# A change to a kernel

A Trainium2 kernel in Tile. Each change is traced through the code before it is run; then its result is given, and at the end why.

## The inputs

From the reference program:

~~~python
D_MODEL = 1024
BATCH = 1
SEQ = 256
DEPTH = 2
FOX_HEADS = 8
FOX_HEAD_DIM = 64
FOX_WIDTH = FOX_HEADS * FOX_HEAD_DIM
MLA_HEADS = 8
MLA_NOPE_DIM = 64
MLA_ROPE_DIM = 32
MLA_V_DIM = 64
MLA_WIDTH = MLA_HEADS * MLA_V_DIM
D_MIX = FOX_WIDTH + MLA_WIDTH
Q_LORA_RANK = 256
KV_LORA_RANK = 128
ROPE_THETA = 10000.0
IN_WIDTH = 3 * FOX_WIDTH + FOX_HEADS + Q_LORA_RANK + KV_LORA_RANK + MLA_ROPE_DIM
Q_BLOCK = 128
N_GROUPS = 8
EXPERTS_PER_GROUP = 4
N_EXPERTS = N_GROUPS * EXPERTS_PER_GROUP
TOP_K_IN_GROUP = 2
D_EXPERT = 256
EXPERT_BLOCK = 128
NORM_EPS = 1e-6
MIX_WIDTH = D_MODEL // 2
RET_HEAD_DIM = 128
RET_HEADS = MIX_WIDTH // RET_HEAD_DIM
RET_CHUNK = 128
ROPE_BASE = 10000.0
RWKV_HEAD_DIM = 64
RWKV_HEADS = MIX_WIDTH // RWKV_HEAD_DIM
DECAY_LORA = 64
AAA_LORA = 64
GATE_LORA = 128
CONV_WIDTH = 3
N_BRANCHES = 3
RET_COLS = 4 * MIX_WIDTH
RWKV_COLS = 3 * MIX_WIDTH + DECAY_LORA + AAA_LORA + GATE_LORA
CONV_COLS = 3 * MIX_WIDTH
N_GROUPS_2 = 4
TOP_K = 2
def setup_inputs(seed=0):
    out = dict(first_inputs(seed))
    for name, value in second_inputs(seed + 1).items():
        if name != "x":
            out[name + "_2"] = value
    return out
def setup_inputs(seed=0):
    import zlib
    import numpy as np
    out = dict(_drawn_inputs(seed))
    spreads = {}
    factors = {'q_norm': 2.889,
     'norm1_g_2': 3.206,
     'norm2_g_2': 3.994,
     'final_norm_g_2': 8.601,
     'b_ada_2': 2.672,
     'b_gate_2': 8.0,
     'ret_gn_g_2': 8.0,
     'rwkv_k_k_2': 17.804,
     'rwkv_gn_g_2': 29.979,
     'b_router_group_2': 22.755,
     'b_router_expert_2': 7.081}
    for name, (base, spread) in spreads.items():
        noise = np.random.default_rng([zlib.crc32(name.encode()), seed]).standard_normal(out[name].shape)
        drawn = base * np.exp(spread * noise) if base else spread * noise
        out[name] = __import__('jax').numpy.asarray(drawn.astype(out[name].dtype))
    for name, factor in factors.items():
        out[name] = (out[name] * factor).astype(out[name].dtype)
    return out
~~~

## The kernel

This version passes the check below. Parts that the changes do not touch are left out, as marked.

~~~python
import math
from contextlib import ExitStack, contextmanager, nullcontext
import numpy as np
import concourse.bass as bass
import concourse.tile as tile
from concourse import mybir
from concourse.bass import ds
F32 = mybir.dt.float32
BF = mybir.dt.bfloat16
F32R = mybir.dt.float32r
I32 = mybir.dt.int32
AF = mybir.ActivationFunctionType
OP = mybir.AluOpType
# ... lines 14 to 34 left out
P2, NP2 = _cols([("norm1", 8), ("norm2", 8), ("mu", 14)])
M2, NM2 = _cols([("b_gate", 24), ("ret_gn", 4), ("w0", 4),
                 ("a0", 4), ("k_k", 4), ("k_a", 4), ("r_k", 4), ("gn", 4), ("conv", 12), ("router", 8 * 36),
# ... lines 38 to 40 left out
C2, NC2 = _cols([("msn", 128), ("msk", 128), ("msl", 64), ("b1t", 64), ("b1l", 64), ("eye", 64), ("lev", 320),
                 ("sel2", 2), ("blk1", 128)])
# ... lines 43 to 56 left out
def consts2():
# ... lines 58 to 61 left out
    return fill(C2, NC2, dict(msn=np.concatenate([r < c, -1.0 * (r <= c)], 1), msk=np.concatenate([r < c, r <= c], 1),
                              msl=c < r, b1t=(r % 2 == 0) & (c == r + 1), b1l=(r % 2 == 1) & (c == r - 1), eye=r == c,
                              lev=np.concatenate(lev, 1), sel2=blk[:, ::64], blk1=blk))
# ... lines 65 to 99 left out
    def tile(self, shape, dt=F32, name=None):
        n, size = int(np.prod(shape[1:])), 2 if dt == BF else 1
        v = self.block[:shape[0], self.used:self.used + -(-n // size)]
        self.used += -(-n // size)
        if dt == BF:
            v = v.bitcast(BF)[:, :n]
        names = "abc"[:len(shape) - 1]
        return v.rearrange(f"p ({' '.join(names)}) -> p {' '.join(names)}", **dict(zip(names, shape[1:])))
class Stream:
# ... lines 109 to 111 left out
        self.pools, self.live, self.held = {}, {}, []
# ... lines 113 to 117 left out
    def pump(self):
        while self.next < len(self.seq):
            rings, parts = self.seq[self.next]
            ring = next((r for r in rings if r in self.pools and self.live[r] < self.pools[r][1]), None)
            if ring is None:
                return
            t = self.pools[ring][0].tile([128, 4096], F32, tag="w" + ring, name="w" + ring)
            for dst, src in parts:
                with self.tc.issue_after(self.last.ins) if self.last is not None else nullcontext():
                    self.last = self.engine.dma_start(dst(t), src)
# ... lines 128 to 135 left out
    def done(self, n=1):
        for _ in range(n):
# ... lines 138 to 140 left out
class Kernel:
# ... lines 142 to 146 left out
        self.offset = {}
# ... lines 148 to 179 left out
    def split(self, pool, src, shape, tags=("wh", "wl"), pool_every=0):
# ... lines 181 to 184 left out
        with self.after_norm():
            nc.scalar.copy(hv, src)
# ... lines 187 to 192 left out
        mm = self.nc.tensor.matmul
        mm(p, lhsT=lhs[0], rhs=rhs[0], start=first, stop=False)
        mm(p, lhsT=lhs[0], rhs=rhs[1], start=False, stop=False)
        self.last_mm = mm(p, lhsT=lhs[1], rhs=rhs[0], start=False, stop=last)
    def warm(self, p, n):
        rhs = self.ident_bf[:, None, :].to_broadcast([128, p.shape[1] // 128, 128])
        for _ in range(n):
# ... lines 200 to 214 left out
    def tok_units(self, pool, psum, w, n, x):
        ps = [psum.tile([128, n], F32, name="ptok", tag="mm") for _ in range(2)]
        for kk in range(4):
            ws = self.split(pool, w[:, 2 * kk:2 * kk + 2, :n], (2, 512)) if n == 512 else self.split_n(pool, w, kk, n)
            for j in range(2):
                k = 2 * kk + j
# ... lines 221 to 223 left out
            if kk < 3:
                yield
        return ps
    def split_n(self, pool, w, kk, n):
        nc = self.nc
        hi = pool.tile([128, 2, 512], F32R, name="wh", tag="wh", bufs=self.wbufs)
        lo = pool.tile([128, 2, 512], F32R, name="wl", tag="wl", bufs=self.wbufs)
        src = w[:, 2 * kk:2 * kk + 2, :n]
        with self.after_norm():
            nc.scalar.copy(hi[:, :, :n], src)
            nc.vector.tensor_tensor(lo[:, :, :n], src, hi[:, :, :n].bitcast(F32), op=OP.subtract)
        return hi, lo
    def split_slot(self, flat, src):
        nc = self.nc
        hi, lo = (flat(n, F32R).rearrange("p (c s) -> p c s", c=4) for n in ("xh", "xl"))
        nc.scalar.copy(hi, src)
        nc.vector.tensor_tensor(lo, src, hi.bitcast(F32), op=OP.subtract)
        return [(hi[:, c], lo[:, c]) for c in range(4)]
    def out_proj(self, pool, psum, work, mg, gate_row, part, tag="t5", bufs=4):
        for c in range(2):
            w = self.st.get().rearrange("p (k c) -> p k c", k=8)
            units = self.tok_units(pool, psum, w, 512, mg)
            for kk in range(3):
                next(units)
                if c and kk == 1:
# ... lines 249 to 275 left out
    def route_start(self, sb, psum, tag, wr, npart, bufs=1):
        self.rt = dict(wr=wr, n=wr.shape[2], ss=sb.tile([128, npart, 2], F32, name="rss"), part=0, npart=npart,
                       lt=psum.tile([128, 2, wr.shape[2]], F32, name="lt", tag=tag, bufs=bufs))
    def route_part(self, psum, tag, bufs, xT, junk, k0, nk):
# ... lines 280 to 284 left out
        for kk in range(0, nk, 2):
            p = psum.tile([128, 2, 2, 128], F32, name="pT", tag=tag, bufs=bufs)
            for i in range(2):
                for t in range(2):
                    k = k0 + kk + i
                    nc.tensor.transpose(p[:, i, t], self.H[:, t, 128 * k:128 * k + 128], self.ident)
            dst = xT[:, 256 * kk:256 * kk + 512]
            if kk % 4 == 0:
                nc.vector.tensor_copy(dst, p.rearrange("p i t s -> p (i t s)"))
            else:
                nc.scalar.copy(dst, p.rearrange("p i t s -> p (i t s)"))
            for i in range(2):
                for t in range(2):
                    k, o = k0 + kk + i, 256 * (kk + i) + 128 * t
                    self.last_lt = nc.tensor.matmul(rt["lt"][:, t], lhsT=xT[:, o:o + 128], rhs=rt["wr"][:, k], start=k == 0 and t == 0,
                                     stop=k == 7, skip_group_check=True)
    def route_end(self, sb, row):
# ... lines 302 to 306 left out
        L = self.logits[:, :, :rt["n"]]
        nc.vector.tensor_tensor(L, rt["lt"], self.rstd[:, :, None].to_broadcast([128, 2, rt["n"]]), op=OP.mult)
        if row is not None:
            nc.vector.tensor_tensor(L, L, row[:, None, :].to_broadcast([128, 2, rt["n"]]), op=OP.add)
    def normed(self, sb, work, psum, flat, hold, gain, shift=None):
        nc = self.nc
        scaled = [flat("scaled"), flat("scaled")]
        r = self.row_rstd(sb, scaled)
        for c in range(2):
            cc = slice(512 * c, 512 * c + 512)
            nc.scalar.activation(scaled[0][:, cc], self.H[:, 0, cc], AF.Copy, scale=r[:, 0:1])
            self.norm_diag = nc.vector.tensor_scalar(scaled[1][:, cc], self.H[:, 1, cc], r[:, 1:2], None, op0=OP.mult)
        hs = hold.tile([128, 4, 4, 256], F32R, name="hT", tag="w" + self.hold)
        self.warm(psum[0].tile([128, 512], F32, name="pwarm", tag="mm"), 10)
        hi, lo = (hs[:, 0], hs[:, 2]), (hs[:, 1], hs[:, 3])
        out = []
        for kk in range(4):
            p = psum[kk % len(psum)].tile([128, 2, 2, 128], F32, name="pT", tag="mm")
            for i in range(2):
                for t in range(2):
                    k = 2 * kk + i
                    nc.tensor.transpose(p[:, i, t], scaled[t][:, 128 * k:128 * k + 128], self.ident)
            for i in range(2):
                k = 2 * kk + i
                h, l = hi[k // 4][:, k % 4], lo[k // 4][:, k % 4]
                src, g = p[:, i].rearrange("p t s -> p (t s)"), gain[:, k:k + 1]
                if shift is None:
                    self.norm_act = nc.scalar.activation(h, src, AF.Copy, scale=g)
                    self.norm_dve = nc.vector.scalar_tensor_tensor(l, src, g, h.bitcast(F32), op0=OP.mult, op1=OP.subtract)
# ... lines 336 to 342 stand in the diff
                        nc.vector.tensor_scalar(f, src, g, b, op0=OP.mult, op1=OP.add)
                    nc.vector.tensor_tensor(l, f, h.bitcast(F32), op=OP.subtract)
                out.append((h, l))
        return out
    def hold_slots(self, rings, n):
        for _ in range(n):
            self.st.add(rings, [])
    def add_moe_loads(self, blk, l, rings):
        gu, dn = self.a[f"gu{blk}_{l}"], self.a[f"dn{blk}_{l}"]
        whole = lambda t: t
        if blk == 1:
            for p in range(NE // 2):
                if p == MID[blk]:
                    self.hold_slots(rings, 2)
                if p == NE // 2 - 1:
                    rings = rings.replace("b", "")
                for ab in range(2):
                    w = 1024 if p == NE // 2 - 1 and ab else 4096
                    self.st.add(rings, [(lambda t, o=o, w=w: t[:, o:o + w], gu[2 * p + ab, :, o:o + w])
                                        for o in range(0, 4096, w)])
                cut = 2 if p == NE // 2 - 1 else 1
                self.st.add(rings, [(lambda t, o=o, w=w: t[:, o:o + w], dn[e, :, i * w:(i + 1) * w])
                                    for w in [2048 // cut] for a, e in enumerate((2 * p, 2 * p + 1)) for i in range(cut)
                                    for o in [2048 * a + i * w]])
        else:
            for e in range(NE):
                if e == MID[blk]:
                    self.hold_slots(rings, 3)
                if e == NE - 1:
# ... lines 372 to 384 left out
        self.offset[name] = o
# ... lines 386 to 392 left out
    def rotary_tables(self, work, blk, name, n, out):
# ... lines 394 to 399 left out
        ang = work.tile([128, 2, n], F32, name="ang", tag="t5", bufs=3)
        for t in range(2):
            nc.vector.tensor_scalar(ang[:, t], inv[:, o:o + n], pf[:, t:t + 1], None, op0=OP.mult)
        k = work.tile([128, 2, n], F32, name="turns", tag="t5", bufs=3)
# ... lines 404 to 415 left out
    def rotate(self, pool, dst, x1, x2, cos, sin, shape, tag, bufs):
# ... lines 417 to 421 left out
        for d, u, v, op in ((dst[0], x1, x2, OP.subtract), (dst[1], x2, x1, OP.add)):
# ... lines 423 to 426 left out
    def add_mixer2_loads(self, l, rings):
        self.add_tiles(f"wm2_{l}", [n for _, _, n in mixer2_tiles()], rings)
# ... lines 429 to 436 left out
    def ada(self, sc, z, bias, mod, work, psum):
# ... lines 438 to 447 left out
        part = work.tile([128, 512], F32, name="adapart", tag="t5", bufs=3)
        nc.scalar.copy(part, pa)
# ... lines 450 to 454 left out
    def row_of(self, psum, dst, col, tag="mm"):
        nc = self.nc
        for c in range(2):
# ... lines 458 to 462 left out
            nc.scalar.copy(dst[:, 512 * c:512 * c + 512], p.rearrange("p a b -> p (a b)"))
    def mixer2(self, l, prm, mod, cs, nslot, hold, spare, spare_ring, late_ring, gs2, row):
        nc, tc = self.nc, self.tc
        norm1, mu = (prm[:, P2[n][0]:sum(P2[n])] for n in ("norm1", "mu"))
        cos, sin = cs
        with ExitStack() as ctx:
# ... lines 469 to 471 left out
            sb = ctx.enter_context(tc.tile_pool(name="m2", bufs=1, reuse_waits="tile"))
            work = ctx.enter_context(tc.tile_pool(name="m2w", bufs=2, reuse_waits="tile"))
            psum = ctx.enter_context(tc.tile_pool(name="m2p", bufs=4, space=PSUM, reuse_waits="tile"))
            flat = lambda name, dt=F32, tag="s": (eslots if tag == "s" else slots).tile([128, 1024], dt, name=name, tag=tag,
                                                                                        bufs=nslot[tag])
            dflat = lambda name, dt=F32: flat(name, dt, "d")
            feat = lambda name, tag="s": flat(name, F32, tag).rearrange("p (c s) -> p c s", c=4)
            tokm = lambda name, tag="s": flat(name, F32, tag).rearrange("p (t d) -> p t d", t=2)
            t5 = lambda shape, name: work.tile(shape, F32, name=name, tag="t5", bufs=3)
            ch = lambda shape, name: psum.tile(shape, F32, name=name, tag="ch", bufs=2)
            par = sb.tile([128, NM2], F32, name="par")
            nc.scalar.dma_start(par, self.a["mix2"][l])
            pv = lambda name: par[:, M2[name][0]:M2[name][0] + M2[name][1]]
            xa, xb = (spare.tile([128, 4096], F32, name=n, tag="w" + spare_ring) for n in ("xa", "xb"))
            carve = Carve(xa).tile
            xslot = lambda i: xb[:, 1024 * i:1024 * i + 1024]
            xfeat = lambda i: xslot(i).rearrange("p (c s) -> p c s", c=4)
            cst = carve([128, NC2])
            nc.scalar.dma_start(cst, self.a["c2"])
            cv = lambda name: cst[:, C2[name][0]:C2[name][0] + C2[name][1]]
            smask = carve([128, 256])
            nc.gpsimd.memset(smask, 1.0)
            nc.gpsimd.memset(smask.rearrange("p (c s) -> p c s", s=64)[:, :, 0:1], 0.0)
            mu1 = sb.tile([128, 14], F32, name="mu1")
            nc.vector.tensor_scalar(mu1, mu, -1.0, 1.0, op0=OP.mult, op1=OP.add)
            gs = sb.tile([128, 8], F32, name="gs")
            nc.vector.scalar_tensor_tensor(gs, mod[:, 8:16], 1.0, norm1, op0=OP.add, op1=OP.mult)
            hT = self.normed(sb, work, [psum], flat, hold, gs, mod[:, 0:8])
            def next_w(n=512, k=8):
# ... lines 501 to 513 stand in the diff
                nc.vector.tensor_reduce(m, xv, axis=AX.X, op=OP.add)
                nc.vector.tensor_scalar(m, m, 1.0 / hd, None, op0=OP.mult)
                nc.vector.tensor_tensor(xv, xv, m[:, :, :, None].to_broadcast([128, 2, nh, hd]), op=OP.subtract)
                sq = tokm("hsq", tag)
                nc.scalar.activation(sq, x, AF.Square)
                va = work.tile([128, 2, nh], F32, name="hv", tag=f"hv{nh}")
                nc.vector.tensor_reduce(va, sq.rearrange("p t (h d) -> p t h d", h=nh), axis=AX.X, op=OP.add)
                nc.vector.tensor_scalar(va, va, 1.0 / hd, eps, op0=OP.mult, op1=OP.add)
                r = work.tile([128, 2, nh], F32, name="hr", tag=f"hr{nh}")
                self.rsqrt(work, r.rearrange("p t h -> p (t h)"), va.rearrange("p t h -> p (t h)"), 2 * nh)
                nc.vector.tensor_tensor(xv, xv, r[:, :, :, None].to_broadcast([128, 2, nh, hd]), op=OP.mult)
            mg = [feat("mg", "d"), feat("mg", "d")]
            def gates(br):
                gt = [feat("gt", "d"), feat("gt", "d")]
                for hc in range(2):
                    w = next_w()
                    for c in range(4):
                        b = pv("b_gate")[:, 8 * br + 4 * hc + c:8 * br + 4 * hc + c + 1]
                        nc.scalar.activation(gt[hc][:, c], fproj(w, c), AF.Sigmoid, bias=b)
                        if c == 3:
                            self.st.done()
                        yield
                return gt
            def branch(br, y, gt, first):
                ys = self.split_slot(dflat, y)
                w = next_w(1024, 4)
                for o2 in range(4):
                    ws = self.split(work, w[:, :, 256 * o2:256 * o2 + 256], (4, 256))
                    for i in range(2):
                        p = psum.tile([128, 256], F32, name="pbr", tag="mm")
                        for k in range(4):
                            self.mm3(p, [x[:, k, 128 * i:128 * i + 128] for x in ws], ys[k], k == 0, k == 3)
                        oc = 2 * o2 + i
                        g, m = gt[oc // 4][:, oc % 4], mg[oc // 4][:, oc % 4]
                        if first:
                            nc.vector.tensor_tensor(m, g, p, op=OP.mult)
                        else:
                            nc.vector.tensor_tensor(g, g, p, op=OP.mult)
                            nc.gpsimd.tensor_tensor(m, m, g, op=OP.add)
                    if o2 == 3:
                        self.st.done()
                    yield
            def dense():
                cv_ = feat("cv", "d")
                w = next_w()
                for c in range(4):
                    nc.scalar.copy(cv_[:, c], fproj(w, c))
                    yield
                self.st.done()
                w = next_w()
                for c in range(4):
                    nc.vector.tensor_tensor(cv_[:, c], cv_[:, c], fproj(w, c), op=OP.mult)
                    yield
                self.st.done()
                cvw = pv("conv").rearrange("p (i c) -> p i c", i=3)
                yc = feat("yc", "d")
# ... lines 570 to 576 stand in the diff
                    nc.vector.tensor_tensor(yc[:, c], yc[:, c], fproj(w, c), op=OP.mult)
                    yield
                self.st.done()
                gt = yield from gates(2)
                yield from branch(2, yc, gt, True)
                decay = feat("decay")
                nc.scalar.dma_start(decay, self.a["decay"].rearrange("p (h i) -> p h i", h=4))
                bc = lambda x, t: x[:, t:t + 1, :].to_broadcast([128, 4, 64])
                def rotated(name, ps):
                    dst = tokm(name)
                    for t, p in enumerate(ps):
                        p = p.rearrange("p (h d) -> p h d", h=4)
                        d = dst[:, t].rearrange("p (h d) -> p h d", h=4)
                        self.rotate(work, (d[:, :, :64], d[:, :, 64:]), p[:, :, :64], p[:, :, 64:], bc(cos, t), bc(sin, t),
                                    [4, 64], "t5", 3)
                    self.st.done()
                    return dst
                def flipped(name, src):
                    tr = feat(name)
                    for h in range(4):
                        p = ch([128, 256], "prt")
                        for t in range(2):
                            nc.tensor.transpose(p[:, 128 * t:128 * t + 128], src[:, t, 128 * h:128 * h + 128], self.ident)
                        nc.scalar.copy(tr[:, h], p)
                    return tr
                rq = rotated("rq", (yield from tproj(next_w())))
                yield
                rk = rotated("rk", (yield from tproj(next_w())))
                yield
                qT = flipped("rqT", rq)
                rv, rg = tokm("rv"), tokm("rg")
                for t, p in enumerate((yield from tproj(next_w()))):
                    nc.scalar.copy(rv[:, t], p)
# ... lines 610 to 619 left out
                def scores(h):
# ... lines 621 to 623 left out
                    sc = t5([128, 384], "rsc")
# ... lines 625 to 628 left out
                for h in range(4):
# ... lines 630 to 638 left out
                    nc.scalar.copy(ro[:, :, 128 * h:128 * h + 128], p)
# ... lines 640 to 643 left out
                yr = feat("yr", "t")
                for c in range(4):
# ... lines 646 to 648 left out
                    nc.vector.tensor_scalar(yr[:, c], p, pv("ret_gn")[:, c:c + 1], None, op0=OP.mult)
# ... lines 650 to 657 left out
            def fill(n):
                for _ in range(n):
# ... lines 660 to 662 left out
            wa = carve([128, 256])
# ... lines 664 to 669 left out
            def project(name, m0, tag="s"):
                dst = feat(name, tag)
                w = next_w()
                for c in range(4):
                    shifted(dst[:, c], w, c, m0 + c)
                self.st.done()
                return dst
            k_ = project("k", 4)
            wal = pv("wa_lora")
            lw, a_ = xfeat(2), feat("a")
            for c in range(4):
                cc = slice(128 * c, 128 * c + 128)
                p = ch([128, 256], "plw")
                nc.tensor.matmul(p, lhsT=wal[:64, cc], rhs=wa[:64], start=True, stop=True)
                nc.scalar.activation(lw[:, c], p, AF.Sigmoid, bias=pv("w0")[:, c:c + 1])
                p = ch([128, 256], "pla")
                nc.tensor.matmul(p, lhsT=wal[64:, cc], rhs=wa[64:], start=True, stop=True)
                nc.scalar.activation(a_[:, c], p, AF.Sigmoid, bias=pv("a0")[:, c:c + 1])
            wr = pv("router").rearrange("p (k c) -> p k c", k=8)
            with tc.issue_after(self.last_mm.ins):
                pw = ch([128, 36], "pshift")
                for k in range(8):
                    nc.tensor.matmul(pw, lhsT=mod[:, 24 + k:25 + k].to_broadcast([128, 128]), rhs=wr[:, k], start=k == 0,
                                     stop=k == 7)
                nc.vector.tensor_tensor(row, row, pw, op=OP.add)
                nc.vector.tensor_tensor(wr, wr, gs2[:, :, None].to_broadcast([128, 8, 36]), op=OP.mult)
            rate = -math.exp(-0.5)
            cum = feat("cum")
            for c in range(4):
                nc.vector.tensor_tensor_scan(cum[:, c], smask, lw[:, c], 0.0, op0=OP.mult, op1=OP.add)
            nc.vector.tensor_tensor(lw, cum, lw, op=OP.subtract)
# ... lines 701 to 707 stand in the diff
                for c in range(4):
                    nc.tensor.matmul(pn[:, t, 2 * c:2 * c + 2], lhsT=sq[:, c, 128 * t:128 * t + 128], rhs=cv("sel2"),
                                     start=True, stop=True)
            kn = carve([128, 2, 8])
            nc.vector.tensor_scalar(kn, pn, 1e-12, None, op0=OP.max)
            kr = carve([128, 2, 8])
            self.rsqrt(sb, kr.rearrange("p t h -> p (t h)"), kn.rearrange("p t h -> p (t h)"), 16)
            for c in range(4):
                nc.vector.tensor_scalar(sq[:, c], a_[:, c], -1.0, pv("k_a")[:, c:c + 1], op0=OP.add, op1=OP.mult)
            nc.vector.scalar_tensor_tensor(k_, sq, 1.0, k_, op0=OP.add, op1=OP.mult)
            kt = k_
            r_ = project("r", 0)
            pk = ch([8, 2, 128], "pk")
# ... lines 721 to 726 stand in the diff
                p = ch([128, 256], "pkr")
                for i in range(2):
                    h = 2 * c + i
# ... lines 730 to 736 stand in the diff
            for h in range(2):
# ... lines 738 to 764 stand in the diff
            m8 = lambda name: cv(name)[:, None, :].to_broadcast([128, 8, 64])
            half = [slice(0, 64), slice(64, 128)]
            pairs = [(c, i) for c in range(4) for i in range(2)]
            def matrices(ct):
                NA[ct], MB[ct] = j8(flat("NA")), j8(xslot(2 + ct))
                xy = tokm("XY")
                X[ct], Y[ct] = j8(xy[:, 0]), j8(xy[:, 1])
                for dst, kind, mask in ((NA[ct], 0, "msn"), (MB[ct], 1, "msk")):
                    for hf in range(2):
                        p = ch([128, 4, 128], "pmat")
                        for c, i in pairs:
                            q = 2 * ct + hf
                            kd = KRv[c // 2][half[i], c % 2, q].rearrange("p k s -> p (k s)")
                            nc.tensor.matmul(p[half[i], c], lhsT=(Bi, Ki)[kind][half[i], c, 64 * q:64 * q + 64], rhs=kd,
                                             start=True, stop=True)
                        nc.vector.tensor_tensor(dst[:, 4 * hf:4 * hf + 4], p,
                                                cv(mask)[:, None, :].to_broadcast([128, 4, 128]), op=OP.mult)
                p = ch([128, 8, 64], "pmat")
                for hf in range(2):
                    for c, i in pairs:
                        q = 2 * ct + hf
                        nc.tensor.matmul(p[half[i], 4 * hf + c], lhsT=KRv[c // 2][half[i], c % 2, q, 0],
                                         rhs=Bi[half[i], c, 64 * q:64 * q + 64], start=True, stop=True)
                na = NA[ct][:, :, :64]
                nc.vector.scalar_tensor_tensor(Y[ct], na, -1.0, m8("b1t"), op0=OP.mult, op1=OP.mult)
                nc.vector.tensor_tensor(Y[ct], Y[ct], m8("eye"), op=OP.add)
                nc.vector.scalar_tensor_tensor(X[ct], p, -1.0, m8("b1l"), op0=OP.mult, op1=OP.mult)
                nc.vector.tensor_tensor(X[ct], X[ct], m8("eye"), op=OP.add)
            def mm8(p, lhs, rhs):
                for j in range(8):
                    for i in range(2):
                        nc.tensor.matmul(p[half[i], j], lhsT=lhs[half[i], j], rhs=rhs[half[i], j], start=True, stop=True)
            Ws = [carve([128, 8, 64]) for _ in range(2)]
            def double(lev):
                W = Ws
                for ct in range(2):
                    p = ch([128, 8, 64], "pw")
                    mm8(p, NA[ct][:, :, :64], X[ct])
                    nc.vector.tensor_tensor(W[ct], p, cv("lev")[:, 64 * lev:64 * lev + 64][:, None, :].to_broadcast(
                        [128, 8, 64]), op=OP.mult)
                fill(1)
                if lev < 4:
                    for ct in range(2):
                        px = ch([128, 8, 64], "px")
                        mm8(px, Y[ct], W[ct])
                        nc.vector.tensor_tensor(X[ct], X[ct], px, op=OP.subtract)
                fill(1)
                for ct in range(2):
                    py = ch([128, 8, 64], "py")
                    mm8(py, W[ct], Y[ct])
                    nc.vector.tensor_tensor(Y[ct], Y[ct], py, op=OP.subtract)
            for ct in range(2):
# ... lines 817 to 823 stand in the diff
                    p = ch([128, 2, 4, 64], "ptr")
                    for hf in range(2):
                        q = 2 * t + hf
                        for c in range(4 if q < 3 or src is v_ else 0):
                            for i in range(2):
# ... lines 829 to 841 stand in the diff
                ct, hf = divmod(q, 2)
                S0, S1 = Sts[q % 2], Sts[(q + 1) % 2]
                nav, mbv = NA[ct][:, 4 * hf:4 * hf + 4], MB[ct][:, 4 * hf:4 * hf + 4]
                pyt = psum.tile([128, 4, 64], F32, name="pyt", tag="y", bufs=1)
                pr = psum.tile([128, 4, 64], F32, name="pr", tag="r", bufs=1)
                def acc(p, lhs, rhs, first):
                    for c, i in pairs:
                        nc.tensor.matmul(p[half[i], c], lhsT=lhs(c)[half[i]], rhs=rhs[half[i], c], start=first and c == 0,
                                         stop=not first, skip_group_check=True)
                kr = lambda k: lambda c: KRv[c // 2][:, c % 2, q, k]
                acc(pr, lambda c: mbv[:, c, :64], Vt[:, q], True)
                if q:
                    acc(pr, kr(0), S0, False)
                nc.vector.tensor_copy(R, pr)
                pu = psum.tile([128, 4, 64], F32, name="pu", tag="r", bufs=1)
                for c, i in pairs:
                    nc.tensor.matmul(pu[half[i], c], lhsT=Y[ct][half[i], 4 * hf + c], rhs=R[half[i], c], start=True, stop=True)
                fill(1)
                nc.vector.tensor_copy(U, pu)
                if q < 3:
# ... lines 862 to 872 stand in the diff
                    acc(pyt, kr(1), S0, False)
                nc.scalar.copy(ytv[:, q], pyt)
                fill(1)
            self.st.ring(spare_ring, spare, 2)
            self.st.pump()
            head_norm(yt.rearrange("p (t d) -> p t d", t=2), 8, 64, 64e-5, "s")
            yw = feat("yw", "t")
            for c in range(4):
                p = ch([128, 256], "pyT")
                for q in range(4):
                    for i in range(2):
                        nc.tensor.matmul(p[half[i], 64 * q:64 * q + 64], lhsT=ytv[:, q, c], rhs=self.ident[:, half[i]],
                                         start=True, stop=True)
                nc.vector.scalar_tensor_tensor(yw[:, c], p, pv("gn")[:, c:c + 1], bon[:, c], op0=OP.mult, op1=OP.add)
                p = ch([128, 256], "pg")
                nc.tensor.matmul(p, lhsT=pv("g_lora")[:, 128 * c:128 * c + 128], rhs=gd, start=True, stop=True)
                nc.vector.tensor_tensor(yw[:, c], yw[:, c], p, op=OP.mult)
            late.append(yw)
            fill(1000)
            g1 = dflat("g1")
            self.row_of(psum, g1, mod[:, 16:24])
            ms = self.split_slot(dflat, mg[0]) + self.split_slot(dflat, mg[1])
            junk = flat("junk", F32, "t")
            self.route_start(sb, psum, "y", wr, 2)
            part = lambda c: self.route_part(psum, "ch", 2, flat("rT", F32, "t"), junk, 4 * c, 4)
            self.out_proj(work, psum, work, ms, g1, part, bufs=3)
            self.route_end(sb, row)
    def mixer1(self, l, prm, cst, bf, cs, nslot, hold, early, filler):
        nc, tc = self.nc, self.tc
        pv = lambda name: prm[:, P1[name][0]:P1[name][0] + P1[name][1]]
        cos, sin = cs
        with ExitStack() as ctx:
            slots = ctx.enter_context(tc.tile_pool(name="m1s", bufs=nslot, reuse_waits="tile"))
            sb = ctx.enter_context(tc.tile_pool(name="m1", bufs=1, reuse_waits="tile"))
            work = ctx.enter_context(tc.tile_pool(name="m1w", bufs=2, reuse_waits="tile"))
            flat = lambda name, dt=F32: slots.tile([128, 1024], dt, name=name, tag="s")
            feat = lambda name: flat(name).rearrange("p (c s) -> p c s", c=4)
# ... lines 910 to 914 left out
            hT = self.normed(sb, work, [psum, att], flat, hold, pv("attn_norm"))
            wA = self.st.get()[:, :8 * 424].rearrange("p (k c) -> p k c", k=8)
            A = sb.tile([128, 2, 424], F32, name="A")
            for t, p in enumerate(self.tok_proj(work, psum, wA, 424, hT)):
                nc.scalar.copy(A[:, t], p)
# ... lines 920 to 948 left out
            qT, kT, fv = feat("fqT"), feat("fkT"), tokm("fv")
            def fox_feat(dst, sc):
                w = self.st.get().rearrange("p (k c) -> p k c", k=8)
                for c in range(4):
                    nc.scalar.activation(dst[:, c], self.feat_proj(work, psum, w, c, hT), AF.Copy, scale=sc)
                self.st.done()
            gens = []
            def fill(n):
                for _ in range(n):
# ... lines 958 to 960 left out
            def fill_ada():
                for _ in range(2):
# ... lines 963 to 966 left out
            junk = work.tile([128, 256], F32, name="junk", tag="t5", bufs=3)
            for t in range(2):
                for i, (c0, n) in enumerate(((8, 256), (264, 128))):
                    with tc.issue_after(ln.ins):
                        nc.scalar.activation(junk[:, :n], A[:, t, c0:c0 + n], AF.Square, scale=n ** -0.5,
# ... lines 972 to 980 left out
            for i, (dst, c0, g) in enumerate(((cqT[:, 0], 8, pv("q_norm")[:, 0:1]), (cqT[:, 1], 136, pv("q_norm")[:, 1:2]),
                                              (ckT, 264, pv("kv_norm")))):
# ... lines 983 to 985 left out
                nc.vector.tensor_scalar(dst, p.rearrange("p t s -> p (t s)"), g, None, op0=OP.mult)
            kpe = work.tile([128, 2, 4, 32], F32, name="kpe", tag="t5", bufs=3)
            self.rotate(work, (kpe[:, :, 0, 0:16], kpe[:, :, 0, 16:32]), A[:, :, 392:408], A[:, :, 408:424], cos, sin,
                        [2, 16], "t5", 3)
# ... lines 990 to 1003 left out
            wr = pv("router").rearrange("p (k c) -> p k c", k=8)
            nc.vector.tensor_tensor(wr, wr, pv("ffn_norm")[:, :, None].to_broadcast([128, 8, 40]), op=OP.mult)
            qn, kn, mv = feat("qn"), feat("kn"), tokm("mv")
            qrT = sb.tile([128, 2, 256], F32, name="qrT")
            def latent():
                def feat_major(dst, lhs, rhs):
# ... lines 1010 to 1012 left out
                    nc.scalar.copy(dst, p)
# ... lines 1014 to 1021 left out
                qr = work.tile([128, 2, 8, 32], F32, name="qr", tag="t5", bufs=3)
                pq4 = pq.rearrange("p t (h d) -> p (t h) d", h=8)
                qr4 = qr.rearrange("p t h d -> p (t h) d")
                for t in range(2):
                    hh = slice(8 * t, 8 * t + 8)
                    bc = lambda x: x[:, t:t + 1, :].to_broadcast([128, 8, 16])
                    self.rotate(work, (qr4[:, hh, :16], qr4[:, hh, 16:]), pq4[:, hh, :16], pq4[:, hh, 16:], bc(cos),
                                bc(sin), [8, 16], "t5", 3)
# ... lines 1030 to 1048 left out
            def attention(psum, V, gain, scores, scale, ready):
                hi, lo = (flat(n, F32R).rearrange("p (c s) -> p c s", c=4) for n in ("mixh", "mixl"))
                sm = work.tile([128, 2, 8], F32, name="sm")
                def finish(pr, ox):
# ... lines 1053 to 1056 left out
                    nc.scalar.activation(hi[:, pr], p, AF.Copy, scale=g)
# ... lines 1058 to 1068 left out
                for pr in range(4):
                    P = [work.tile([128, 384], F32, name=f"P{i}") for i in range(2)]
                    nm = work.tile([128, 2, 2], F32, name="nm")
                    for i in range(2):
                        for t, (q, c) in enumerate(span):
                            nc.vector.tensor_reduce(nm[:, i, t:t + 1], ps[i][:, c], axis=AX.X, op=OP.max)
                        nc.vector.tensor_scalar(nm[:, i], nm[:, i], -scale, None, op0=OP.mult)
                        for t, (q, c) in enumerate(span):
                            nc.scalar.activation(P[i][:, c], ps[i][:, c], AF.Exp, bias=nm[:, i, t:t + 1], scale=scale,
# ... lines 1078 to 1080 left out
                    for i in range(2):
# ... lines 1082 to 1085 left out
                        (nc.scalar.copy if i else nc.vector.tensor_copy)(PT[i], pt)
# ... lines 1087 to 1100 left out
                    sq = work.tile([128, 2, 2, 64], F32, name="sq", tag="t5", bufs=3)
                    nc.scalar.activation(sq, ox, AF.Square, scale=0.125)
# ... lines 1103 to 1127 left out
            attention(att, fv, pv("fox_out"), fox_scores, 1.0, lambda pr, h, l: mixed.append((h, l)))
# ... lines 1129 to 1161 left out
            attention(att, mv, pv("mla_out"), mla_scores, 96.0 ** -0.5, ready)
            junk = work.tile([128, 512], F32, name="junk", tag="t5", bufs=3)
# ... lines 1164 to 1189 left out
        m1, m2 = (small.tile(groups, F32, name=n) for n in ("m1", "m2"))
# ... lines 1191 to 1201 left out
        nc.vector.tensor_reduce(m2, el2, axis=AX.X, op=OP.max)
        tt(sel, ig, gi[:, :, None].to_broadcast(groups), op=OP.is_equal)
        c2 = small.tile(every, F32, name="c2")
        tt(c2, el2, spread(m2), op=OP.is_equal)
# ... lines 1206 to 1253 left out
    def gather(self, psum, xg, disp, gain, shift, w, both=False):
        nc = self.nc
        for half in range(2):
# ... lines 1257 to 1262 left out
            for i in range(4):
                k = 4 * half + i
                g, b = gain[:, k:k + 1], 0.0 if shift is None else shift[:, k:k + 1]
                if both and i % 2:
                    nc.vector.tensor_scalar(xg[:, k], p[:, i], g, b, op0=OP.mult, op1=OP.add)
                else:
                    nc.scalar.activation(xg[:, k], p[:, i], AF.Identity, scale=g, bias=b)
# ... lines 1270 to 1278 left out
    def moe(self, blk, l, gain, shift, gate_col, nring, final):
        nc, tc = self.nc, self.tc
        iota = self.c("iota1")
        with ExitStack() as ctx:
            self.ring(ctx, "b", nring)
            sb = ctx.enter_context(tc.tile_pool(name="moe", bufs=1, reuse_waits="tile"))
# ... lines 1285 to 1311 left out
            def combine(q):
# ... lines 1313 to 1317 left out
                nc.scalar.copy(P, pt)
# ... lines 1319 to 1324 left out
            if gate_col is not None:
# ... lines 1326 to 1350 left out
            def down(u, dn, pgu):
# ... lines 1352 to 1354 left out
                Y = state[q][2]
# ... lines 1356 to 1369 left out
                for ab, e in enumerate(es):
                    for jo in range(4):
                        dst, src = Y[32 * e:32 * e + 32, 256 * jo:256 * jo + 256], pd[32 * jo:32 * jo + 32, ab]
                        if gate_row is None:
                            nc.vector.tensor_copy(dst, src)
                        else:
                            g = gate_row[32 * jo:32 * jo + 32, 256 * jo:256 * jo + 256]
                            nc.vector.tensor_tensor(dst, src, g, op=OP.mult)
            def spilled(slots):
                Y = work.tile([128, D], F32, name="Y", bufs=1)
# ... lines 1380 to 1389 left out
            for u in range(units):
# ... lines 1391 to 1393 left out
                if u == MID[blk]:
                    combine(q - 1)
                    slots = [self.st.get() for _ in range(2 if blk == 1 else 3)]
                    spilled(slots)
                    self.st.done(len(slots))
                gus = [self.st.get() for _ in range(2)]
                dn = self.st.get()
                if u == units - 1 and final is not None:
# ... lines 1402 to 1415 left out
            if final is not None:
                small = [G[:, 0, 2 * i:2 * i + 2] for i in range(3)]
                self.final_norm(block, block[:, 3 * D:], small, blk == 2)
    def add_out(self, work, p, t, c, gate_row, tag="ygate", bufs=2):
        nc = self.nc
        h = self.H[:, t, 512 * c:512 * c + 512]
        if gate_row is None:
# ... lines 1423 to 1474 left out
    def overflow_fetch(self, blk, l, sb, work, psum, slots, tables, gain, shift, b):
# ... lines 1476 to 1478 left out
        sl = slice(0, 1) if b is None else ds(b, 1)
        pcol = sb.tile([128, 2, 1], F32, name="pcol")
        nc.vector.tensor_copy(pcol, ptab[:, :, sl])
        gcol = sb.tile([128, 2, 1], F32, name="gcol")
        nc.vector.tensor_copy(gcol, gtab[:, :, sl])
        ecol = sb.tile([1, 1], I32, name="ecol")
        nc.vector.tensor_copy(ecol, eid[:, sl])
        ev = nc.values_load(ecol[0:1, 0:1], min_val=0, max_val=NE - 1)
        gu, dn = self.a[f"gu{blk}_{l}"], self.a[f"dn{blk}_{l}"]
# ... lines 1488 to 1496 left out
        nc.vector.tensor_tensor(gdo, disp, gcol.to_broadcast([128, 2, CAP]), op=OP.mult)
# ... lines 1498 to 1504 left out
        nc.scalar.copy(P, pt)
        return tiles, d, xo, P
    def overflow_block(self, blk, work, psum, acc, fetched, Y, gate_row):
        nc = self.nc
        tiles, d, xo, P = fetched
# ... lines 1510 to 1534 left out
        for jo in range(4):
            dst, src = Yo[:, 256 * jo:256 * jo + 256], pd[32 * jo:32 * jo + 32]
            if gate_row is None:
                nc.vector.tensor_copy(dst, src)
            else:
                nc.vector.tensor_tensor(dst, src, gate_row[32 * jo:32 * jo + 32, 256 * jo:256 * jo + 256], op=OP.mult)
# ... lines 1541 to 1544 left out
    def final_block(self, blk, gain):
        ring = next(r for r, (_, cap) in self.st.pools.items() if self.st.live[r] < cap and r in ("aq" if blk == 1 else "cyfs"))
# ... lines 1547 to 1551 left out
    def final_norm(self, block, junk, small, last):
# ... lines 1553 to 1560 left out
        nc.scalar.activation(self.H[:, 0], gained[0], AF.Copy, scale=r[:, 0:1])
# ... lines 1562 to 1565 left out
    def run(self):
# ... lines 1567 to 1569 left out
        prm2 = g.tile([128, 2, NP2], F32, name="prm2")
# ... lines 1571 to 1580 left out
        with ExitStack() as ctx:
# ... lines 1582 to 1600 left out
            cv = lambda name: c1[:, C1[name][0]:C1[name][0] + C1[name][1]]
            cmask = prms.tile([128, 128], BF, name="cmask")
            nc.gpsimd.tensor_copy(cmask, cv("cmask"))
            sel = prms.tile([24, 8], BF, name="sel24")
            nc.gpsimd.tensor_copy(sel, cv("sel24")[:24])
            nc.vector.tensor_tensor(self.tri_bf, cv("tri_i"), self.ident, op=OP.subtract)
            cst = (cv("tri_i"), self.c("one").to_broadcast([128, 128]), cmask, sel)
# ... lines 1608 to 1626 left out
            prms = ctx.enter_context(tc.tile_pool(name="prm2", bufs=1, reuse_waits="tile"))
# ... lines 1628 to 1631 left out
                gs2 = prms.tile([128, 8], F32, name="gs2")
# ... lines 1633 to 1644 left out
def _pack(inp):
# ... lines 1646 to 1654 left out
    prm1, prm2 = np.zeros((2, 128, NP1), np.float32), np.zeros((2, 128, NP2), np.float32)
    mix2 = np.zeros((2, 128, NM2), np.float32)
    def put(dst, table, l, name, v):
        c, n = table[name]
        dst[l, :, c:c + n] = v
# ... lines 1660 to 1662 left out
    for l in range(2):
# ... lines 1664 to 1666 left out
        o[f"wm2_{l}"] = np.concatenate([lay(x[n][l][c] if n == "w_branch_2" else x[n][l][:, c[0]:c[1]])
                                        for n, c, _ in mixer2_tiles()])
        for name, src in (("attn_norm", "attn_norm"), ("q_norm", "q_norm"), ("kv_norm", "kv_norm"),
                          ("fox_out", "fox_out_norm"), ("mla_out", "mla_out_norm"), ("ffn_norm", "ffn_norm")):
            put(prm1, P1, l, name, _feat(x[src][l]))
        put(prm1, P1, l, "router", router(x["w_group"], x["w_router"], l))
        for name, src in (("norm1", "norm1_g"), ("norm2", "norm2_g"), ("b_gate", "b_gate"), ("ret_gn", "ret_gn_g"),
                          ("mu", "rwkv_mu"), ("w0", "rwkv_w0"), ("a0", "rwkv_a0"), ("k_k", "rwkv_k_k"),
                          ("k_a", "rwkv_k_a"), ("r_k", "rwkv_r_k"), ("gn", "rwkv_gn_g"), ("conv", "conv_w")):
# ... lines 1676 to 1701 left out
~~~

## The check

Each version is built for the chip and then run in the instruction-level simulator with its race detector on. The run must end, and the outputs must be finite and agree with the reference within bounds. A version can fail by a data race, a semaphore race, a deadlock, NaN or inf, wrong values, a read of memory that it has not written, or a refusal by the build. The simulator fills memory that was never written with NaN and refuses most reads of bytes that still belong to an earlier tile. Tile gives a tile its slot at its first write; tiles of one tag take their slots in the order in which the code first writes them, while other ready work may be reordered; a deadlock over slots is found when the kernel is built.

## Change 1, to the kernel above

~~~diff
--- before.py
+++ after.py
@@ -336,7 +336,7 @@
                 else:
                     b = shift[:, k:k + 1]
                     nc.scalar.activation(h, src, AF.Identity, scale=g, bias=b)
-                    f = work.tile([128, 256], F32, name="hf", tag="shm")
+                    f = work.tile([128, 256], F32, name="hf", tag="t5", bufs=3)
                     if i:
                         nc.scalar.activation(f, src, AF.Identity, scale=g, bias=b)
                     else:
@@ -501,13 +501,14 @@
                 return self.st.get()[:, :k * n].rearrange("p (k c) -> p k c", k=k)
             fproj = lambda w, c: self.feat_proj(work, psum, w, c, hT)
             tproj = lambda w: self.tok_units(work, psum, w, 512, hT)
+            moved = [sb.tile([128, 256], F32, name=f"shm{i}") for i in range(2)]
+            for m in moved:
+                nc.gpsimd.memset(m[:, :1], 0.0)
             def shifted(dst, w, c, mc):
                 p = fproj(w, c)
-                m = work.tile([128, 256], F32, name="shm", tag="shm")
-                nc.scalar.activation(m, p, AF.Copy, scale=mu[:, mc:mc + 1])
-                nc.vector.scalar_tensor_tensor(dst[:, 1:], p[:, 1:], mu1[:, mc:mc + 1], m[:, :255], op0=OP.mult,
-                                               op1=OP.add)
-                nc.vector.tensor_scalar(dst[:, :1], p[:, :1], mu1[:, mc:mc + 1], None, op0=OP.mult)
+                m = moved[mc % 2]
+                nc.scalar.activation(m[:, 1:], p[:, :255], AF.Copy, scale=mu[:, mc:mc + 1])
+                nc.vector.scalar_tensor_tensor(dst, p, mu1[:, mc:mc + 1], m, op0=OP.mult, op1=OP.add)
             def head_norm(x, nh, hd, eps, tag):
                 xv = x.rearrange("p t (h d) -> p t h d", h=nh)
                 m = work.tile([128, 2, nh], F32, name="hm", tag=f"hm{nh}")
@@ -570,7 +571,7 @@
                 w = next_w()
                 for c in range(4):
                     u = cv_[:, c]
-                    nc.vector.tensor_scalar(yc[:, c], u, cvw[:, 2, c:c + 1], None, op0=OP.mult)
+                    nc.scalar.activation(yc[:, c], u, AF.Copy, scale=cvw[:, 2, c:c + 1])
                     for i, d in ((1, 1), (0, 2)):
                         nc.vector.scalar_tensor_tensor(yc[:, c, d:], u[:, :256 - d], cvw[:, i, c:c + 1], yc[:, c, d:],
                                                        op0=OP.mult, op1=OP.add)
@@ -701,7 +702,7 @@
             nc.scalar.activation(lw, lw, AF.Exp, scale=rate)
             kk, sq = feat("kk"), xfeat(3)
             for c in range(4):
-                nc.vector.tensor_scalar(kk[:, c], k_[:, c], pv("k_k")[:, c:c + 1], None, op0=OP.mult)
+                nc.scalar.activation(kk[:, c], k_[:, c], AF.Copy, scale=pv("k_k")[:, c:c + 1])
             nc.scalar.activation(sq, kk, AF.Square)
             pn = ch([128, 2, 8], "pn")
             for t in range(2):
@@ -721,6 +722,10 @@
             for t in range(2):
                 nc.tensor.transpose(pk[:, t], kr[:, t], self.ident)
             v_ = project("v", 8, "t")
+            bon = feat("bon", "t")
+            for c in range(4):
+                nc.vector.scalar_tensor_tensor(bon[:, c], r_[:, c], pv("r_k")[:, c:c + 1], kt[:, c], op0=OP.mult,
+                                               op1=OP.mult)
             krT = carve([8, 256])
             nc.vector.tensor_copy(krT, pk.rearrange("p t s -> p (t s)"))
             for c in range(4):
@@ -730,7 +735,7 @@
                     nc.tensor.matmul(p[64 * i:64 * i + 64], lhsT=self.ident[:8, h:h + 1].to_broadcast([8, 64]), rhs=krT,
                                      start=True, stop=True)
                 nc.vector.tensor_tensor(kk[:, c], kk[:, c], p, op=OP.mult)
-            nc.gpsimd.tensor_tensor(a_, a_, kk, op=OP.mult)
+            nc.vector.tensor_tensor(a_, a_, kk, op=OP.mult)
             KR = [xslot(0), xslot(1)]
             KRv = [x.rearrange("p (c q k s) -> p c q k s", c=2, q=4, k=2) for x in KR]
             by_chunk = lambda x, h: x[:, 2 * h:2 * h + 2].rearrange("p c (q s) -> p c q s", q=4)
@@ -738,27 +743,18 @@
                 nc.vector.tensor_tensor(KRv[h][:, :, :, 0], by_chunk(kk, h), by_chunk(lw, h), op=OP.mult)
             e = feat("e")
             nc.scalar.activation(e, cum, AF.Exp, scale=-rate)
-            Ki, Bi = feat("Ki"), feat("Bi")
+            Ki, Bi = kt, a_
             nc.vector.tensor_tensor(Bi, a_, e, op=OP.mult)
             nc.vector.tensor_tensor(Ki, kt, e, op=OP.mult)
             e = feat("e")
             nc.scalar.activation(e, cum, AF.Exp, scale=rate)
             for h in range(2):
                 nc.vector.tensor_tensor(KRv[h][:, :, :, 1], by_chunk(r_, h), by_chunk(e, h), op=OP.mult)
-            for c in range(4):
-                nc.vector.scalar_tensor_tensor(r_[:, c], r_[:, c], pv("r_k")[:, c:c + 1], kt[:, c], op0=OP.mult,
-                                               op1=OP.mult)
-            lamc, nlam = (sb.tile([128, 4, 4], F32, name=n) for n in ("lamc", "nlam"))
+            lamc = sb.tile([128, 4, 4], F32, name="lamc")
             nc.vector.tensor_copy(lamc, e[:, :, 63::64])
-            nc.vector.tensor_scalar(nlam, lamc, -1.0, None, op0=OP.mult)
-            for dst, src, lam in ((kt, Ki, lamc), (a_, Bi, nlam)):
-                dst, src = (x.rearrange("p c (q s) -> p (c q) s", q=4) for x in (dst, src))
-                nc.vector.tensor_tensor(dst, src, lam.rearrange("p c q -> p (c q)")[:, :, None].to_broadcast([128, 16, 64]),
-                                        op=OP.mult)
-            bon = feat("bon", "t")
             for c in range(4):
                 p = ch([128, 256], "pbon")
-                nc.tensor.matmul(p, lhsT=cv("blk1"), rhs=r_[:, c], start=True, stop=True)
+                nc.tensor.matmul(p, lhsT=cv("blk1"), rhs=bon[:, c], start=True, stop=True)
                 nc.vector.tensor_tensor(bon[:, c], v_[:, c], p, op=OP.mult)
             NA, MB, X, Y = ([None] * 2 for _ in range(4))
             j8 = lambda x: x.rearrange("p (j x) -> p j x", j=8)
@@ -817,7 +813,7 @@
                 matrices(ct)
             tokp = lambda name: flat(name).rearrange("p (q c x) -> p q c x", q=4, c=4)
             toks = []
-            for name, src in (("Vt", v_), ("Kt", kt), ("Bt", a_)):
+            for name, src in (("Vt", v_), ("Kt", Ki), ("Bt", Bi)):
                 dst = tokp(name)
                 toks.append(dst)
                 for t in range(2):
@@ -829,13 +825,13 @@
                                 nc.tensor.matmul(p[half[i], hf, c], lhsT=src[:, c, 64 * q:64 * q + 64],
                                                  rhs=self.ident[:, half[i]], start=True, stop=True)
                     n = 2 if not t or src is v_ else 1
-                    nc.scalar.copy(dst[:, 2 * t:2 * t + n], p[:, :n])
+                    nc.scalar.activation(dst[:, 2 * t:2 * t + n], p[:, :n], AF.Copy, scale=-1.0 if src is Bi else 1.0)
                 fill(1)
             Vt, Kt, Bt = toks
             for lev in range(5):
                 double(lev)
             Sts = [carve([128, 4, 64]) for _ in range(2)]
-            R, U, sl = (carve([128, 4, 64]) for _ in range(3))
+            R, U = (carve([128, 4, 64]) for _ in range(2))
             yt = flat("yt")
             ytv = yt.rearrange("p (q c v) -> p q c v", q=4, c=4)
             for q in range(4):
@@ -862,11 +858,10 @@
                     pz = ch([128, 4, 64], "pz")
                     acc(pz, lambda c: Kt[:, q, c], Vt[:, q], True)
                     acc(pz, lambda c: Bt[:, q, c], U, False)
+                    lam = lamc[:, :, q:q + 1].to_broadcast([128, 4, 64])
                     if q:
-                        nc.gpsimd.tensor_tensor(sl, S0, lamc[:, :, q:q + 1].to_broadcast([128, 4, 64]), op=OP.mult)
-                        nc.vector.tensor_tensor(S1, sl, pz, op=OP.add)
-                    else:
-                        nc.vector.tensor_copy(S1, pz)
+                        nc.vector.tensor_tensor(S1, S0, pz, op=OP.add)
+                    nc.vector.tensor_tensor(S1, S1 if q else pz, lam, op=OP.mult)
                 acc(pyt, lambda c: mbv[:, c, 64:], Vt[:, q], True)
                 acc(pyt, lambda c: nav[:, c, 64:], U, False)
                 if q:
~~~

### Trace

1. Hunks in order.
- H1: `hf` in `normed` moves from tag "shm" to tag "t5", bufs=3.
- H2: two `sb` tiles `shm0`, `shm1` [128,256] with column 0 zeroed on GpSimd; `shifted` writes `m[:, 1:]` and does one full-width vector op.
- H3, H4: `yc` and `kk` scalings move from VectorE to ScalarE Copy with a pointer scale.
- H5: `bon` (tag "t") is allocated earlier and written with `r_ * r_k * kt`.
- H6: `a_ *= kk` moves from GpSimd to VectorE.
- H7: `Ki, Bi` alias `kt, a_`; the in-place `r_` product, `nlam` and the lam scaling of `kt`, `a_` go; the `pbon` matmul reads `bon`.
- H8, H9: loop tuple names `Ki`, `Bi`; the evacuation becomes an activation with `scale=-1.0 if src is Bi`.
- H9, H10: `sl` goes; the state update becomes `(S0 + pz) * lam`.

2. H1, slots. Can "t5" run out inside `normed`? Each `f` is written, then read once by `tensor_tensor(l, f, h...)`. Trips k=0,1,2 take three slots; k=3 waits for the subtract of k=0, which depends only on `p` and `h`; k=7 waits on k=4 likewise. `t5` in `mixer2` also says `bufs=3`, so the counts agree. Other "t5" shapes include [128,384], so 1 KiB tiles do not grow the tag. `mixer1` passes no `shift` and never reaches this branch. `row_rstd` is left out.

3. H1 and H2, space. Tag "shm" in `work` had 2 × 1024 B and now has no users. `sb` gains 2 × 1024 B and loses `nlam` (64 B). The carve block loses `sl`. Net growth is nil.

4. H2, values. Old: `dst[j] = p[j]*mu1 + mu*p[j-1]` for j in 1..255, `dst[0] = p[0]*mu1`. New: `m[j] = mu*p[j-1]` for j in 1..255 from `p[:, :255]`, `m[0] = 0`, so both agree. Who writes column 0 before the first read? `nc.gpsimd.memset(m[:, :1], 0.0)` stands before `shifted` is defined, targets SBUF, and nothing overwrites column 0. The `for m in moved` variable does not leak: `shifted`, `head_norm` and `branch` bind their own `m`.

5. H2, hazards. For "k", mc = 4,5,6,7 use moved 0,1,0,1; "r" with mc 0..3 and "v" with 8..11 alternate the same way. The write at mc=6 follows the read at mc=4 on the same tile, a write-after-read that Tile tracks. ScalarE and VectorE both read `p`, but the vector op reads `m`, so it waits for the activation and no bank collision arises. The vector op has one PSUM tensor input; the Trainium skill, "PSUM — Partial Sum Buffer", allows at most one. The calls with mc 12, 13 are left out.

6. H3, H4. Both read and write SBUF, with a [128,1] fp32 scale; the Trainium skill, "ScalarE: Activation LUTs", gives the result as func(scale·in + bias) with per-partition pointer operands. `cvw[:, 2, c:c + 1]` has shape [128,1]. The later `yc[:, c, d:]` updates read the tile and are ordered after it. `kk` takes `k_` before `k_` is overwritten by `scalar_tensor_tensor(k_, sq, 1.0, k_...)`; that is now a cross-engine write-after-read on one tile, still tracked.

7. H5, values. Is `kt` still unscaled when `bon` is formed? The lines stand after `kt = k_`, `r_ = project("r", 0)` and before `tensor_tensor(Ki, kt, e)`. The old product also used `kt` before its scaling, so the value is equal. `r_` is now left intact, and `KRv[...,1]` reads the raw `r_` as it did. For c=0..3 the matmul reads `bon[:, c]` (fp32, like `r_`), then `tensor_tensor(bon[:, c], v_[:, c], p)` overwrites it after `p` is complete.

8. H5, slots on "t". Does the first-write order change? Old: `v_`, then `bon`, later `yw`, with `yr` arriving through `fill`. New: the printed lines between `project("v", 8, "t")` and the old place of `bon` hold no `fill` and no other "t" tile, so the order and the peak count are unchanged. If `bon` needs a slot freed earlier, its holder precedes `v_` in the code. On "s" two tiles disappear; `kt` and `a_` lived until the token loop already, so pressure only falls.

9. H6, H7, aliasing. `Bi = a_ * e` and `Ki = kt * e` run in place with identical access patterns. Readers of unscaled `a_`: the `sq` loop and `a_ *= kk`, both earlier. Readers of unscaled `kt`: `bon` only. `matrices` needs `Ki`, `Bi` without lam, which is what these tiles now hold, since the lam loop is removed. The removed block carried data dependencies on `nlam`, `kt`, `a_`, `r_`; `lamc` is still written from `e[:, :, 63::64]`, shape [128,4,4].

10. H8, H9. Does `src is Bi` pick the right trip? `Bi` is the object `a_`; `v_` and `Ki` are other objects, so only "Bt" gets −1.0. For Vt, t=0,1 copy n=2 each. For Kt and Bt, t=0 copies q=0,1 and t=1 copies n=1, q=2; `p[:, 1]` unwritten at q=3 is not read. `Kt[:, q]` is used only for q<3. The `half[i]` indexing of the identity matmuls is unchanged.

11. H10, layout. Old `Kt` carried `lamc[p, c, q]` on the key feature p of `src`. In `acc(pz, Kt[:, q, c], Vt[:, q])` the columns of `lhsT` become the output partitions of `pz`. Is that partition the same key feature? The old line multiplied `S0` by `lamc[:, :, q:q + 1]` broadcast and added `pz`, which fixes the partition and c of `S` and `pz` as those of `lamc`. So old `pz` = lam·(Kiᵀ V − Biᵀ U), provided the token tiles keep key columns in that arrangement.

12. That proviso needs a test. The printed matmul is `matmul(p[half[i], hf, c], lhsT=src[:, c, 64q:64q+64], rhs=ident[:, half[i]])`: out[token, x] = src[64i + x, c, token], placed on partitions of half i. So `Kt[half i, q, c][token, x]` holds feature 64i+x, and `pz[half i, c]` has partition 64i+x. This matches `lamc[64i+x, c, q]`; factoring lam out is exact algebra.

13. H10, trips. q=0: S0=Sts[0] unread, S1=Sts[1] = `pz * lam`, one PSUM input. q=1: S0=Sts[1], S1=Sts[0] = S0+pz, then times lam; the first write of Sts[0] comes before the in-place read. q=2: S0=Sts[0], S1=Sts[1]; `acc(pyt, kr(1), S0)` reads S0, not the tile being written, and the q=1 readers of Sts[1] are ordered before by write-after-read. q=3 only reads Sts[1]. The PSUM start flags in `acc` are untouched. Removing `sl` shifts no later carve into unwritten use. Rounding differs only at fp32 level: `Ki` grows by at most exp(0.607·64) ≈ e^39, inside fp32 range, and lam is a common factor per row, so relative error is unchanged.

14. Weighing. No fault was found in values, slots, space or operand rules. The riskiest new access is the full-width read of `moved[mc % 2]`, closed by `nc.gpsimd.memset(m[:, :1], 0.0)`; next is the in-place `Ki`, closed by `bon` being formed before it. The remaining risk lies in unprinted lines touching "t5" or `shifted`. The version is expected to pass.

Verdict before the run: it passes the check (chance of passing: 85 in 100).

### Result

The version passed the check.

## Why change 1 passed

A near version deadlocked:

~~~text
DeadlockException: Deadlock detected!
Tile gs2_13653 (needed by I-13654, InstTensorScalarPtr from kernel.py::1629) is waiting for a slot of tag 'gs2' (without tag= or offset=, a tile's tag is its name) of pool 'prm2' (bufs=1); all of that tag's slots are held by gs2_6816.
Tile shm_6928 (needed by I-6930, InstMemset from kernel.py::506) is waiting for a slot of tag 'shm' (without tag= or offset=, a tile's tag is its name) of pool 'm2' (bufs=1); all of that tag's slots are held by shm_6927.
[cut]
~~~

From that version to this one:

~~~diff
--- before.py
+++ after.py
@@ -502,5 +502,5 @@
             fproj = lambda w, c: self.feat_proj(work, psum, w, c, hT)
             tproj = lambda w: self.tok_units(work, psum, w, 512, hT)
-            moved = [sb.tile([128, 256], F32, name="shm") for _ in range(2)]
+            moved = [sb.tile([128, 256], F32, name=f"shm{i}") for i in range(2)]
             for m in moved:
                 nc.gpsimd.memset(m[:, :1], 0.0)
@@ -723,4 +723,8 @@
                 nc.tensor.transpose(pk[:, t], kr[:, t], self.ident)
             v_ = project("v", 8, "t")
+            bon = feat("bon", "t")
+            for c in range(4):
+                nc.vector.scalar_tensor_tensor(bon[:, c], r_[:, c], pv("r_k")[:, c:c + 1], kt[:, c], op0=OP.mult,
+                                               op1=OP.mult)
             krT = carve([8, 256])
             nc.vector.tensor_copy(krT, pk.rearrange("p t s -> p (t s)"))
@@ -740,5 +744,5 @@
             e = feat("e")
             nc.scalar.activation(e, cum, AF.Exp, scale=-rate)
-            Ki, Bi = feat("Ki"), feat("Bi")
+            Ki, Bi = kt, a_
             nc.vector.tensor_tensor(Bi, a_, e, op=OP.mult)
             nc.vector.tensor_tensor(Ki, kt, e, op=OP.mult)
@@ -747,13 +751,9 @@
             for h in range(2):
                 nc.vector.tensor_tensor(KRv[h][:, :, :, 1], by_chunk(r_, h), by_chunk(e, h), op=OP.mult)
-            for c in range(4):
-                nc.vector.scalar_tensor_tensor(r_[:, c], r_[:, c], pv("r_k")[:, c:c + 1], kt[:, c], op0=OP.mult,
-                                               op1=OP.mult)
             lamc = sb.tile([128, 4, 4], F32, name="lamc")
             nc.vector.tensor_copy(lamc, e[:, :, 63::64])
-            bon = feat("bon", "t")
             for c in range(4):
                 p = ch([128, 256], "pbon")
-                nc.tensor.matmul(p, lhsT=cv("blk1"), rhs=r_[:, c], start=True, stop=True)
+                nc.tensor.matmul(p, lhsT=cv("blk1"), rhs=bon[:, c], start=True, stop=True)
                 nc.vector.tensor_tensor(bon[:, c], v_[:, c], p, op=OP.mult)
             NA, MB, X, Y = ([None] * 2 for _ in range(4))
~~~

The change holds because the two shift buffers carry different names: `moved = [sb.tile([128, 256], F32, name=f"shm{i}") for i in range(2)]`. The pool `sb` is opened as `name="m2", bufs=1`, so each tag has one slot (from the code). The message states the deciding rule: without tag= or offset=, a tile's tag is its name. With `shm0` and `shm1` there are two tags and two slots, so both tiles can stay live. They must, because `nc.gpsimd.memset(m[:, :1], 0.0)` zeroes column 0 only once and `shifted` alternates through `moved[mc % 2]` for the whole projection phase.

The near version wrote `name="shm"` for both tiles. The second memset (I-6930, for shm_6928) needs the single slot held by shm_6927. That tile is released only after its last read in `shifted`. In `project("k", 4)`, the trips mc=4 and mc=6 use the first tile and mc=5 the second. The last release likely waits behind work that needs the second tile, through engine order or slots; the message is cut and does not print the cycle. The wait of gs2_13653 on tag 'gs2' in pool 'prm2' is likely a consequence, since gs2_6816 is still read inside the stuck `mixer2`.

The kernel before the change used `work.tile(..., tag="shm")` once per call in a bufs=2 pool, each tile dying after its reads. The build finds this deadlock, so no program results.

On a chip. No chip run of this version is shown, and a pass in the simulator leaves that open.

The trace in hindsight. The trace never tested the real risk. Step 3 counted "2 × 1024 B" in `sb`, which assumes two slots, without noting that `sb` has bufs=1 and that only the distinct names supply the second slot. Steps 4, 7, 11 and 12 closed the value risks correctly; step 11 left a proviso on the layout that only step 12 tested. Step 14 ranked the zeroed column as riskiest rather than the slot count. Steps 2, 5 and 8 rested partly on left-out lines (`row_rstd`, the calls with mc 12 and 13, `nslot`).

To carry over. When a change replaces a per-call tile with several long-lived tiles built in a list, check that each has its own name or tag, or that `bufs` covers all tiles live together, since without tag= or offset= a tile's tag is its name.
